# A change to a kernel

A Trainium2 kernel in Tile for eight cores. Each change is traced through the code before it is run; then its result is given, and at the end why.

## The inputs

From the reference program:

~~~python
D_MODEL = 1024
BATCH = 1
SEQ = 128
DEPTH = 1
DEC_BATCH = 1
DEC_SEQ = 1024
PAST_LEN = 128
GRID_W = 64
D_RNN = 1024
N_LRU_HEADS = 4
LRU_HEAD_DIM = D_RNN // N_LRU_HEADS
LRU_C = 8.0
CONV_W = 4
CONV_LEFT = 2
CONV_RIGHT = 1
D_FNET = 512
N_FNET_GROUPS = 8
FNET_GROUP_DIM = D_FNET // N_FNET_GROUPS
N_IN = 2 * D_RNN + D_FNET + 2 * D_MODEL
D_FF = ((8 * D_MODEL + 3 * 256 - 1) // (3 * 256)) * 256
EPS = 1e-6
kernel_name = "hybrid_rglru_fnet_diffusion_step"
_drawn_inputs = setup_float32
def setup_float32(seed: int = 0) -> dict:
    key = jax.random.key(0)
    ks = jax.random.split(key, 26)
    f32 = jnp.float32
    nrm = lambda k, s, sc: jax.random.normal(k, s, f32) * sc
    u = jax.random.uniform(ks[15], (DEPTH, 2, D_RNN), f32, minval=0.9, maxval=0.999)
    a0 = u ** (1.0 / LRU_C)
    lru_lambda = jnp.log(a0) - jnp.log1p(-a0)
    return {
        "x_prompt": nrm(ks[0], (BATCH, SEQ, D_MODEL), 1.0),
        "x_sample": nrm(ks[1], (DEC_BATCH, DEC_SEQ, D_MODEL), 1.0),
        "state_lru": nrm(ks[2], (DEC_BATCH, DEPTH, 2, D_RNN), 0.5),
        "c": nrm(ks[3], (DEC_BATCH, D_MODEL), 1.0),
        "c_ctx": nrm(ks[4], (D_MODEL,), 1.0),
        "norm1_g": 1.0 + nrm(ks[5], (DEPTH, D_MODEL), 0.02),
        "norm2_g": 1.0 + nrm(ks[6], (DEPTH, D_MODEL), 0.02),
        "ada_w": nrm(ks[7], (DEPTH, D_MODEL, 6 * D_MODEL), 0.02),
        "ada_b": nrm(ks[8], (DEPTH, 6 * D_MODEL), 0.02),
        "w_in": nrm(ks[9], (DEPTH, D_MODEL, N_IN), D_MODEL ** -0.5),
        "b_in": nrm(ks[10], (DEPTH, N_IN), 0.02),
        "conv_w": nrm(ks[11], (DEPTH, CONV_W, D_RNN), CONV_W ** -0.5),
        "conv_b": nrm(ks[12], (DEPTH, D_RNN), 0.02),
        "lru_wa": nrm(ks[13], (DEPTH, 2, N_LRU_HEADS, LRU_HEAD_DIM, LRU_HEAD_DIM), LRU_HEAD_DIM ** -0.5),
        "lru_ba": nrm(ks[14], (DEPTH, 2, D_RNN), 0.02),
        "lru_wx": nrm(ks[16], (DEPTH, 2, N_LRU_HEADS, LRU_HEAD_DIM, LRU_HEAD_DIM), LRU_HEAD_DIM ** -0.5),
        "lru_bx": nrm(ks[17], (DEPTH, 2, D_RNN), 0.02),
        "lru_lambda": lru_lambda,
        "w_lru_out": nrm(ks[18], (DEPTH, D_RNN, D_MODEL), D_RNN ** -0.5),
        "w_fnet_out": nrm(ks[19], (DEPTH, D_FNET, D_MODEL), D_FNET ** -0.5),
        "w_out": nrm(ks[20], (DEPTH, D_MODEL, D_MODEL), D_MODEL ** -0.5),
        "ffn_w_in": nrm(ks[21], (DEPTH, D_MODEL, 2 * D_FF), D_MODEL ** -0.5),
        "ffn_w_out": nrm(ks[22], (DEPTH, D_FF, D_MODEL), D_FF ** -0.5),
        "final_g": 1.0 + nrm(ks[23], (D_MODEL,), 0.02),
    }
def setup_float32(seed=0):
    import zlib
    import numpy as np
    out = dict(_drawn_inputs(seed))
    spreads = {}
    factors = {'norm1_g': 4.608, 'norm2_g': 7.801, 'lru_ba': 8.0, 'lru_bx': 7.469, 'final_g': 2.907}
    for name, (base, spread) in spreads.items():
        noise = np.random.default_rng([zlib.crc32(name.encode()), seed]).standard_normal(out[name].shape)
        drawn = base * np.exp(spread * noise) if base else spread * noise
        out[name] = __import__('jax').numpy.asarray(drawn.astype(out[name].dtype))
    for name, factor in factors.items():
        out[name] = (out[name] * factor).astype(out[name].dtype)
    return out
def setup_inputs():
    return {k: jnp.asarray(v).astype(jnp.bfloat16) for k, v in setup_float32(0).items()}
~~~

## The kernel

This version passes the check below.

~~~python
import ml_dtypes
import numpy as np
from concourse import mybir
import concourse.bass as bass
from concourse.libnrt import PhysicalAddress
from concourse.replica_groups import get_dma_mask_from_physical, logical_to_physical_core_id
AF = mybir.ActivationFunctionType
OP = mybir.AluOpType
F32 = mybir.dt.float32
BF = mybir.dt.bfloat16
GROUPS = [list(range(8))]
D = 1024
EPS = 1e-6
KB = 1024
def input_shard_spec():
    ch = ("core_a", "core_b", "hbm")
    hd = ("core_a", "core_b")
    return {
        "conv_w": (None, None, ch),
        "conv_b": (None, ch),
        "lru_wa": (None, None, hd, None, "hbm"),
        "lru_wx": (None, None, hd, None, "hbm"),
        "lru_ba": (None, None, ch),
        "lru_bx": (None, None, ch),
        "lru_lambda": (None, None, ch),
        "state_lru": (None, None, None, ch),
    }
def _constants():
    c = np.zeros((128, 9, 128), np.float64)
    n = np.arange(128)
    th = 2 * np.pi * np.outer(n, n) / 128
    c[:, 0] = np.cos(th)
    c[:, 1] = -np.sin(th)
    r, w8 = n // 8, n % 8
    th = 2 * np.pi * np.outer(r, r) / 16
    same = (w8[:, None] == w8[None, :])
    c[:, 2] = np.cos(th) * same
    c[:, 3] = -np.sin(th) * same
    d = np.arange(64)
    th = 2 * np.pi * np.outer(d, d) / 64
    co, si = np.cos(th), np.sin(th)
    for o in (0, 64):
        c[:64, 4, o:o + 64], c[64:, 4, o:o + 64] = co, si
        c[:64, 5, o:o + 64], c[64:, 5, o:o + 64] = -si, co
    for b in (0, 64):
        c[b:b + 64, 6, b:b + 64] = co
        c[b:b + 64, 7, b:b + 64] = si
    c[:, 8] = np.eye(128)
    return c.reshape(128, 1152).astype(ml_dtypes.bfloat16)
def _parity():
    m = np.zeros((8, 128, 2), np.float32)
    for r in range(8):
        o = (r % 2) * 64
        m[r, o:o + 64, 0] = (128 * 64) ** -0.5
        m[r, o:o + 64, 1] = 1.0 / 256.0
    return m
def _mask(arm, src, dst):
    base = arm.logical - arm.logical % 8
    return get_dma_mask_from_physical(*[logical_to_physical_core_id(base + r, arm.node_id_4) for r in (src, dst)])
def _target(arm, rank):
    r = arm.logical % 8
    pa = PhysicalAddress.from_phys(logical_to_physical_core_id(arm.logical - r + rank, arm.node_id_4), node_id=arm.node_id_4)
    return dict(pid=pa.pnc, routing_id=pa.rid, dma_engine_mask=_mask(arm, r, rank))
def kernel(tc, ins, outs):
    nc = tc.nc
    E = mybir.EngineType
    with tc.sbuf_pool(name="small", bufs=1) as S, tc.sbuf_pool(name="big", bufs=1) as B, \
            tc.psum_pool(name="ps", bufs=6) as PS, tc.psum_pool(name="ps2", bufs=2) as PS2, \
            nc.allow_non_contiguous_dma(reason="small strided loads"), \
            tc.manual_schedule():
        _body(tc, ins, outs, S, B, PS, PS2)
def _body(tc, ins, outs, S, B, PS, PS2):
    nc = tc.nc
    pe, act, dve, pool, sp = nc.tensor, nc.scalar, nc.vector, nc.gpsimd, nc.sync
    pid = nc.partition_id()
    half = pid % 2
    SYNC = mybir.DependencyInfo(mybir.DependencyClass.Sync, mybir.DependencyReason.DATA)
    def after(later, earlier):
        tc.add_manual_dep(later.ins, earlier.ins.name, SYNC, reason="keep the DMA queues short")
    def big(shape, dt, off, name, **kw):
        return B.tile(shape, dt, offset=off, name=name, **kw)
    def bank(shape, dt=F32):
        return PS.tile(shape, dt, name="mm")
    def sbank(shape, dt=F32):
        return PS2.tile(shape, dt, name="sm")
    WL, WO, WF, XT = 132 * KB, 148 * KB, 164 * KB, 172 * KB
    aXO = 36 * KB
    aDIR = 52 * KB
    aXR = aDIR + 27648
    aXC = aXR + 2336
    aXN = 88 * KB
    aW = aXN + 18432
    aG = aW + 9216
    aWX = aG + 9216
    aDG = aWX + 2048
    aFX = aDG + 1024
    M1 = S.tile([128, 8, 4], F32, name="M1")
    M2 = S.tile([128, 8, 8], F32, name="M2")
    xg = [big([128, 8, 2, 144], BF, aDIR + 4608 * h, "xg%d" % h) for h in range(4)]
    first = tc.collective(replica_groups=GROUPS, shared_outs=[M1[:]] + [x[:] for x in xg], sems=5)
    c = first.__enter__()
    one = S.tile([128, 1], F32, name="one")
    dve.memset(one[:], 1.0)
    brows = ins["b_in"][0].rearrange("(r p) -> r p", p=128)
    V1 = S.tile([32, 128], BF, name="V1")
    V2 = S.tile([32, 128], BF, name="V2")
    dve.memset(V1[:], 0.0)
    vrow, nrow = {}, [0, 0]
    def vload(key, src, n, w=0, eng=None):
        r = nrow[w]
        (eng or pool).dma_start(out=(V1, V2)[w][r:r + n, :], in_=src)
        vrow[key] = (w, r)
        nrow[w] += n
    warm = S.tile([128, 1], F32, name="warm")
    cc = S.tile([128, 2, 8], BF, name="cc")
    act.dma_start(out=cc[:, 0, :], in_=ins["c_ctx"].rearrange("(p k) -> p k", k=8))
    act.dma_start(out=cc[:, 1, :], in_=ins["c"][0].rearrange("(p k) -> p k", k=8))
    act.activation(warm[:], one[:], AF.Tanh)
    cst = S.tile([128, 9, 128], BF, name="cst")
    const_dram = nc.inline_tensor(_constants(), name="dft_table")
    par_dram = nc.inline_tensor(_parity(), name="parity_table")
    F128r, F128i, Ar, Ai, Bre, Bim, Dr, Di, ident = [cst[:, i, :] for i in range(9)]
    xo_s = big([128, D], BF, aXO, "xo_s")
    xo_p = big([128, D], BF, aXO + 2 * KB, "xo_p")
    dve.memset(xo_p[:], 0.0)
    xn = [big([128, 2, 144], BF, aXO + 4 * KB + 576 * h, "xn%d" % h) for h in range(4)]
    aw1 = big([128, 8, 256], BF, aXO + 7 * KB, "aw1")
    aw2 = big([128, 8, 512], BF, aDIR + 18432, "aw2")
    adar = ins["ada_w"][0].rearrange("(p k) n -> p k n", k=8)
    W = big([128, 8, 576], BF, aW, "W")
    winr = ins["w_in"][0].rearrange("(k p) n -> p k n", p=128)
    wax = big([128, 2, 2, 2, 128], BF, aWX, "wax")
    def load_w(c0, n, o):
        return sp.dma_start(out=W[:, :, o:o + n], in_=winr[:, :, bass.ds(c0, n)])
    sp.dma_start(out=xo_s[:], in_=ins["x_sample"][0, bass.ds(pid * 128, 128), :])
    sp.dma_start(out=xo_p[0:16], in_=ins["x_prompt"][0, bass.ds(pid * 16, 16), :])
    sp.dma_start(out=aw1[:], in_=adar[:, :, bass.ds(pid * 256, 256)])
    sp.dma_start(out=cst[:].rearrange("p a b -> p (a b)"), in_=const_dram[:, :])
    load_w(pid * 128, 128, 0)
    vload("g1", ins["norm1_g"][0].rearrange("(k p) -> k p", p=128), 8, eng=sp)
    vload("cw", ins["conv_w"][0], 4, eng=sp)
    vload("cb", ins["conv_b"][:, :], 1, eng=sp)
    vload("ba", ins["lru_ba"][0], 2, eng=sp)
    vload("bxg", ins["lru_bx"][0], 2, eng=sp)
    vload("lam", ins["lru_lambda"][0], 2, eng=sp)
    load_w(pid * 128 + 1024, 128, 128)
    ab = S.tile([128, 768], BF, name="ab")
    dve.memset(ab[:], 0.0)
    dve.memset(V2[:], 0.0)
    vload("st", ins["state_lru"][0, 0], 2, 1, sp)
    vload("by", brows[bass.ds(pid + 8, 1)], 1, 1, sp)
    vload("bga", brows[bass.ds(pid + 20, 1)], 1, 1, sp)
    vload("bgb", brows[bass.ds(pid + 28, 1)], 1, 1, sp)
    vload("g2", ins["norm2_g"][0].rearrange("(k p) -> k p", p=128), 8, 1, sp)
    vload("fg", ins["final_g"].rearrange("(k p) -> k p", p=128), 8, 1, sp)
    bfc = nrow[1]
    sp.dma_start(out=V2[bfc:bfc + 1, 0:64], in_=ins["b_in"][:, bass.ds(pid * 64 + 2048, 64)])
    sp.dma_start(out=ab[0:1, 256:768], in_=ins["ada_b"][:, bass.ds(pid * 512 + 2048, 512)])
    pm = S.tile([128, 2], F32, name="pm")
    sp.dma_start(out=pm[:], in_=par_dram[bass.ds(pid, 1)].rearrange("o p f -> (o p) f"))
    pool.dma_start(out=ab[0:1, 0:256], in_=ins["ada_b"][:, bass.ds(pid * 256, 256)])
    vload("bx", brows[bass.ds(pid, 1)], 1)
    ones = S.tile([1, 128], BF, name="ones")
    dve.memset(ones[:], 1.0)
    onesq = S.tile([128, 128], BF, name="onesq")
    dve.memset(onesq[:], 1.0)
    mh = S.tile([128, 1], F32, name="mh")
    dve.memset(mh[:], -0.5)
    qb = S.tile([128, 1], F32, name="qb")
    dve.memset(qb[:], 0.25)
    epst = S.tile([128, 1], F32, name="epst")
    dve.memset(epst[:], EPS)
    xr = big([128, 1158], BF, aXR, "xr")
    for o, n in ((0, 2), (130, 3), (1157, 1)):
        dve.memset(xr[:, o:o + n], 0.0)
    def rsqrt(dst, src):
        dve.tensor_scalar(dst, src, 1.0 / D, EPS, OP.mult, OP.add)
        pool.tensor_tensor(dst, dst, mh[0:dst.shape[0], 0:1].to_broadcast(list(dst.shape)), OP.pow)
    jA = big([128, 512], BF, aXO + 11 * KB, "jA")
    jD = big([128, 512], BF, aXO + 13 * KB, "jD")
    ss = S.tile([128, 4], F32, name="ss")
    rs = S.tile([128, 2], F32, name="rs")
    dve.memset(ss[:], 1.0)
    th = S.tile([128, 2, 8], F32, name="th")
    act.activation(th[:], cc[:], AF.Tanh, scale=0.5)
    cs = S.tile([128, 8, 2], BF, name="cs")
    cs32 = S.tile([128, 2, 8], F32, name="cs32")
    dve.scalar_tensor_tensor(cs32[:], th[:], 1.0, cc[:], OP.add, OP.mult)
    dve.tensor_scalar_mul(cs[:].rearrange("p k v -> p v k"), cs32[:], 0.5)
    for j, (x, m) in enumerate(((xo_s, 128), (xo_p, 16))):
        a, b = x[0:m, 0:512], x[0:m, 512:1024]
        act.activation(jA[0:m], a, AF.Square, accum_out=ss[0:m, j:j + 1])
        dve.scalar_tensor_tensor(jD[0:m], b, 1.0, b, OP.mult, OP.mult, accum_out=ss[0:m, 2 + j:3 + j])
    dve.tensor_add(ss[:, 0:2], ss[:, 0:2], ss[:, 2:4])
    rsqrt(rs[:], ss[:, 0:2])
    dgs = S.tile([128, 128], BF, name="dgs")
    dgp = S.tile([128, 16], BF, name="dgp")
    dve.tensor_scalar_mul(dgs[:], ident, rs[:, 0:1])
    dve.tensor_scalar_mul(dgp[:], ident[:, 0:16], rs[:, 1:2])
    def fill(n):
        ps = bank([128, 4, 128])
        for _ in range(n):
            pe.matmul(ps[:], onesq[:], onesq[:].unsqueeze(1).to_broadcast([128, 4, 128]), start=True, stop=True)
    fill(15)
    mod1 = S.tile([128, 4], F32, name="mod1")
    mod2 = S.tile([128, 8], F32, name="mod2")
    def ada(aw, ntn, o, mod):
        ps = sbank([128, ntn, 2])
        for nt in range(ntn):
            for kt in range(8):
                pe.matmul(ps[:, nt, :], aw[:, kt, nt * 128:(nt + 1) * 128], cs[:, kt, :], start=(kt == 0), stop=False)
            pe.matmul(ps[:, nt, :], ab[:, o + nt * 128:o + (nt + 1) * 128], onesq[:, 0:2], start=False, stop=True)
        dve.tensor_copy(mod[:], ps[:].rearrange("p a b -> p (a b)"))
    ada(aw1, 2, 0, mod1)
    for h in range(4):
        ps = bank([128, 2, 144])
        for j in range(2):
            k = h * 2 + j
            pe.matmul(ps[:, j, 16:144], xo_s[:, k * 128:(k + 1) * 128], dgs[:], start=True, stop=True)
            pe.matmul(ps[:, j, 0:16], xo_p[:, k * 128:(k + 1) * 128], dgp[:], start=True, stop=True)
        if h % 2 == 0:
            act.copy(xn[h][:], ps[:])
        else:
            dve.tensor_copy(xn[h][:], ps[:])
    VT = [S.tile([128, 32], F32, name="VT%d" % w) for w in range(2)]
    def vtrans(w):
        vps = sbank([128, 32], BF)
        pe.transpose(vps[:], (V1, V2)[w][:], ident[0:32, 0:32])
        dve.tensor_copy(VT[w][:], vps[:])
    def vcol(key, n=1, o=0):
        w, r = vrow[key]
        return VT[w][:, r + o:r + o + n]
    vtrans(0)
    fill(7)
    incs = []
    pairs = [(M1, mod1, "R p f -> S p R f")] + [(o, i, "R p k t -> S p R k t") for o, i in zip(xg, xn)]
    for k, (o, i, p) in enumerate(pairs):
        incs.append(c.remote_dma_broadcast_einops(o[:], i[:], remote_sem=c.sems[k], repeat=p))
    for k, (o, i, p) in enumerate(pairs):
        c.wait_inc(c.sems[k], incs[k], acquire=[o[:]])
    first.__exit__(None, None, None)
    bulk, chained = [], [True]
    def bulk_load(out, in_):
        i = sp.dma_start(out=out, in_=in_)
        if len(bulk) < 3:
            after(i, conv_done)
        depth = 3 if len(bulk) < 12 else 2
        if len(bulk) >= 3 and chained[0]:
            after(i, bulk[-depth])
        bulk.append(i)
        return i
    load_w(pid * 128 + 2560, 128, 256)
    diag = big([128, 4, 128], BF, aDG, "diag")
    for k in range(4):
        pool.tensor_scalar_mul(diag[:, k, :], ident, vcol("cw", 1, k))
    sq = S.tile([128, 6], F32, name="sq")
    act.activation(sq[:, 0:2], vcol("lam", 2), AF.Abs)
    act.activation(sq[:, 2:4], sq[:, 0:2], AF.Exp, scale=-1.0)
    act.activation(sq[:, 4:6], sq[:, 2:4], AF.Ln, bias=1.0)
    act.activation(warm[:], one[:], AF.Tanh)
    M1v = M1[:].rearrange("p r (n v) -> p v (r n)", v=2)
    M2v = M2[:].rearrange("p r (n v) -> p v (r n)", v=2)
    G1 = S.tile([128, 2, 8], F32, name="G1")
    sh = S.tile([128, 2, 8], F32, name="sh")
    for v in range(2):
        dve.scalar_tensor_tensor(G1[:, v, :], M1v[:, v, 8:16], 1.0, vcol("g1", 8), OP.add, OP.mult)
    modp = dve.tensor_copy(sh[:], M1v[:, :, 0:8])
    after(load_w(pid * 64 + 2048, 64, 512), modp)
    for g, nm in enumerate(("lru_wa", "lru_wx")):
        for kt, hv in ((0, half), (1, 1 - half)):
            sp.dma_start(out=wax[:, kt, :, g, :], in_=ins[nm][0, :, 0, bass.ds(hv * 128, 128)].rearrange("d k n -> k d n"))
    sp.dma_start(out=aw2[:], in_=adar[:, :, bass.ds(pid * 512 + 2048, 512)])
    xnT = big([128, 8, 1152], BF, aXN, "xnT")
    for k in range(8):
        for v, sl, dl in ((0, slice(0, 16), slice(0, 128)), (1, slice(16, 144), slice(128, 1152))):
            src = xg[k // 2][:, :, k % 2, sl]
            dst = xnT[:, k, dl].rearrange("p (r t) -> p r t", r=8)
            if k in (3, 5, 7) and v == 1:
                act.activation(dst, src, AF.Identity, scale=G1[:, v, k:k + 1], bias=sh[:, v, k:k + 1])
            else:
                dve.tensor_scalar(dst, src, G1[:, v, k:k + 1], sh[:, v, k:k + 1], OP.mult, OP.add)
    s2 = S.tile([128, 2], F32, name="s2")
    mx = S.tile([128, 2], F32, name="mx")
    dve.tensor_scalar(mx[:], vcol("lam", 2), -1.0, 0.0, OP.mult, OP.max)
    dve.tensor_add(mx[:], mx[:], sq[:, 4:6])
    dve.tensor_scalar_mul(s2[:], mx[:], -4.0)
    hb = S.tile([128, 4], F32, name="hb")
    dve.tensor_scalar_mul(hb[:], vcol("ba", 4), 0.5)
    CH = ((0, 128, 0), (128, 512, 1), (640, 512, 1))
    def zmm(t, ch):
        t0, n, v = ch
        ps = bank([128, n])
        for kt in range(8):
            pe.matmul(ps[:], W[:, kt, t * 128:(t + 1) * 128], xnT[:, kt, t0:t0 + n], start=(kt == 0), stop=(kt == 7))
        return ps
    pss = [bank([128, n]) for t0, n, v in CH]
    psy = [bank([128, n]) for t0, n, v in CH]
    def zpart(t, pp, *kts):
        for kt in kts:
            for (t0, n, v), ps in zip(CH, pp):
                pe.matmul(ps[:], W[:, kt, t * 128:(t + 1) * 128], xnT[:, kt, t0:t0 + n], start=(kt == 0), stop=(kt == 7))
    xoT = S.tile([128, 8, 144], BF, name="xoT")
    def own_t(k0, k1):
        ps = sbank([128, k1 - k0, 144])
        for k in range(k0, k1):
            pe.matmul(ps[:, k - k0, 16:144], xo_s[:, k * 128:(k + 1) * 128], ident, start=True, stop=True)
            pe.matmul(ps[:, k - k0, 0:16], xo_p[:, k * 128:(k + 1) * 128], ident[:, 0:16], start=True, stop=True)
        return ps
    for h in range(4):
        zpart(0, pss, 2 * h, 2 * h + 1)
        zpart(1, psy, h)
    for j, ((t0, n, v), ps) in enumerate(zip(CH, pss)):
        o = t0 + (2 if v == 0 else 5)
        if j == 1:
            act.activation(xr[:, o:o + n], ps[:], AF.Identity, bias=vcol("bx"))
        else:
            dve.tensor_scalar_add(xr[:, o:o + n], ps[:], vcol("bx"))
    xo = big([128, 1152], BF, aXC, "xc_own")
    xp = big([128, 1152], BF, aXC + 2304, "xc_partner")
    for j, (t0, n, v) in enumerate(CH):
        o = t0 + (0 if v == 0 else 3)
        ps = bank([128, n])
        for k in range(4):
            pe.matmul(ps[:], diag[:, k, :], xr[:, o + k:o + k + n], start=(k == 0), stop=(k == 3))
        if j == 1:
            act.activation(xo[:, t0:t0 + n], ps[:], AF.Identity, bias=vcol("cb"))
        else:
            conv_done = dve.tensor_scalar_add(xo[:, t0:t0 + n], ps[:], vcol("cb"))
    with tc.collective(replica_groups=GROUPS, shared_outs=[xp[:]], sems=1, stream="pair") as c:
        for arm in tc.SwitchCoreId([mybir.EngineType.Pool]):
            t = _target(arm, (arm.logical % 8) ^ 1)
            assert t["dma_engine_mask"].bit_count() == 16
            c.remote_dma(xp[:], xo[:], remote_sem=c.sems[0], **t)
        c.wait_inc(c.sems[0], 16, acquire=[xp[:]])
    wl = big([128, 8, D], BF, WL, "wl")
    wo = big([128, 8, D], BF, WO, "wo")
    wf = big([128, 4, D], BF, WF, "wf")
    wfr = ins["w_fnet_out"][0].rearrange("(k p) n -> p k n", p=128)
    wlr = ins["w_lru_out"][0].rearrange("(k p) n -> p k n", p=128)
    wor = ins["w_out"][0].rearrange("(k p) n -> p k n", p=128)
    after(load_w(pid * 128 + 3584, 128, 384), conv_done)
    for t, r, n in ((wf, wfr, 4), (wl, wlr, 8), (wo, wor, 8)):
        for k in range(0, n, 2):
            bulk_load(t[:, k:k + 2, :], r[:, k:k + 2, :])
    ffr = ins["ffn_w_in"][0].rearrange("(k p) (u n) -> p k u n", p=128, u=2)
    fin = []
    NG = (3, 3, 3, 3, 3, 3, 2, 2)
    G0 = (0, 3, 6, 9, 12, 15, 18, 20)
    def load_fin(g):
        w = NG[g] * 128
        t = big([128, 8, 2, w], BF, G0[g] * 4 * KB, "fin%d" % g)
        for u in range(2):
            for k in (0, 4):
                n = 4
                bulk_load(t[:, k:k + n, u, :], ffr[:, k:k + n, u, G0[g] * 128:G0[g] * 128 + w])
        fin.append(t)
    for g in range(3):
        load_fin(g)
    gy = big([128, 8, 144], BF, aG, "gy")
    gat = big([128, 8, 144], BF, aG + 2304, "gat")
    gbt = big([128, 8, 144], BF, aG + 4608, "gbt")
    ft = big([128, 8, 144], BF, aG + 6912, "ft")
    def split(tl, ch):
        t0, n, v = ch
        if v == 0:
            return tl[:, :, 0:16]
        s = (t0 - 128) // 128
        return tl[:, s:s + n // 128, 16:144]
    def tok(ap, ch):
        return ap.rearrange("p (s t) -> p s t", t=16 if ch[2] == 0 else 128)
    zpart(1, psy, 4, 5)
    vtrans(1)
    zpart(1, psy, 6, 7)
    zbh = S.tile([128, 2], F32, name="zbh")
    dve.tensor_scalar_mul(zbh[:], vcol("bga", 2), 0.5)
    yx = big([128, 1152], F32, aXO + 4 * KB, "yx")
    yw = big([128, 1152], F32, aXO + 9 * KB, "yw")
    for (t0, n, v), ps in zip(CH, psy):
        dve.tensor_scalar_add(yx[:, t0:t0 + n], ps[:], vcol("by"))
    A_, GI, Q_, MU = [], [], [], []
    for d in range(2):
        o = aDIR + d * 13824
        A_.append(big([128, 1152], F32, o, "A%d" % d))
        Q_.append(big([128, 1152], F32, o + 4608, "Q%d" % d))
        GI.append(big([128, 1152], BF, o + 9216, "GI%d" % d))
        MU.append(big([128, 1152], BF, o + 11520, "MU%d" % d))
    def lru_tanh(d):
        for ch in CH:
            t0, n, v = ch
            sl = slice(t0, t0 + n)
            for g in range(2):
                ps = bank([128, n])
                for kt, src in ((0, xo), (1, xp)):
                    pe.matmul(ps[:], wax[:, kt, d, g, :], src[:, sl], start=(kt == 0), stop=(kt == 1))
                dst = A_[d] if g == 0 else GI[d]
                act.activation(dst[:, sl], ps[:], AF.Tanh, scale=0.5, bias=hb[:, 2 * g + d:2 * g + d + 1])
    def lru_act(d):
        act.activation(A_[d][:], A_[d][:], AF.Exp, scale=s2[:, d:d + 1], bias=s2[:, d:d + 1])
    def lru_in(d):
        dve.scalar_tensor_tensor(GI[d][:], GI[d][:], 1.0, xo[:], OP.add, OP.mult)
    def lru_q(d):
        dve.tensor_mul(Q_[d][:], A_[d][:], A_[d][:])
    xfT = big([64, 1152], BF, aFX, "xfT")
    def fproj(ch):
        t0, n, v = ch
        ps = bank([64, n])
        for kt in range(8):
            pe.matmul(ps[:], W[:, kt, 512:576], xnT[:, kt, t0:t0 + n], start=(kt == 0), stop=(kt == 7))
        dve.tensor_scalar_add(xfT[:, t0:t0 + n], ps[:], VT[1][0:64, bfc:bfc + 1])
    for k0, k1 in ((0, 3), (3, 6), (6, 8)):
        dve.tensor_copy(xoT[:, k0:k1, :], own_t(k0, k1)[:])
    fproj(CH[0])
    dve.tensor_mul(yw[:], yx[:], yx[:])
    dve.tensor_scalar(yw[:], yw[:], 0.044715, 1.0, OP.mult, OP.add)
    dve.tensor_mul(yw[:], yw[:], yx[:])
    pool.tensor_scalar_mul(yx[:], yx[:], 0.5)
    lru_tanh(0)
    ada(aw2, 4, 256, mod2)
    with tc.collective(replica_groups=GROUPS, shared_outs=[M2[:]], sems=1) as c:
        inc = c.remote_dma_broadcast_einops(M2[:], mod2[:], remote_sem=c.sems[0], repeat="R p f -> S p R f")
        c.wait_inc(c.sems[0], inc, acquire=[M2[:]])
    lru_act(0)
    lru_in(0)
    lru_q(0)
    lru_tanh(1)
    lru_act(1)
    xfs = big([128, 8, 64], BF, XT, "xfs")
    VTs = big([128, 16, 8, 8], BF, XT + KB, "VTs")
    U = big([128, 8, 2, 128], BF, XT + 3 * KB, "U")
    xfp = S.tile([128, 64], BF, name="xfp")
    VTp = S.tile([128, 128], BF, name="VTp")
    fproj(CH[1])
    lru_q(1)
    fproj(CH[2])
    ps_a1 = zmm(2, CH[1])
    def scan(d):
        dve.tensor_mul(GI[d][:], MU[d][:], GI[d][:])
        for sl, h0 in ((slice(0, 128), 0.0), (slice(128, 1152), vcol("st", 1, d))):
            a, b = A_[d][:, sl], GI[d][:, sl]
            if d == 1:
                a, b = a[:, ::-1], b[:, ::-1]
            dve.tensor_tensor_scan(b, a, b, h0, OP.mult, OP.add)
    def gate(t, tl, ch, ps):
        act.activation(split(tl, ch), tok(ps[:], ch), AF.Tanh, scale=0.5, bias=zbh[:, t - 2:t - 1])
    psx = sbank([128, 9, 64], BF)
    pe.transpose(psx[:, 8, :], xfT[:, 0:128], ident[0:64, 0:64])
    for j in range(8):
        pe.transpose(psx[:, j, :], xfT[:, 128 + j:1152:8], ident[0:64, 0:64])
    act.activation(MU[0][:], Q_[0][:], AF.Sqrt, scale=-0.25, bias=qb[:])
    act.activation(MU[1][:], Q_[1][:], AF.Sqrt, scale=-0.25, bias=qb[:])
    ps_a0 = zmm(2, CH[0])
    ps_a2 = zmm(2, CH[2])
    scan(0)
    lru_in(1)
    act.activation(yw[:], yw[:], AF.Tanh, scale=0.7978845608028654)
    act.copy(xfs[:], psx[:, 0:8, :])
    act.copy(xfp[:], psx[:, 8, :])
    gate(2, gat, CH[1], ps_a1)
    gate(2, gat, CH[0], ps_a0)
    yb = big([128, 1152], BF, aXO + 14 * KB - 512, "yb")
    pool.tensor_mul(yw[:], yw[:], yx[:])
    pool.tensor_add(yb[:], yw[:], yx[:])
    psv = sbank([128, 128])
    pe.matmul(psv[0:64, :], xfp[:], F128r, start=True, stop=True)
    pe.matmul(psv[64:128, :], xfp[:], F128i, start=True, stop=True)
    for h in range(2):
        ps = bank([128, 4, 128])
        for k in range(4):
            pe.matmul(ps[0:64, k, :], xfs[:, h * 4 + k, :], Ar, start=True, stop=True)
            pe.matmul(ps[64:128, k, :], xfs[:, h * 4 + k, :], Ai, start=True, stop=True)
        act.copy(VTs[:, :, :, h * 4:h * 4 + 4].rearrange("p r w j -> p j r w"),
                 ps[:].rearrange("p j (r w) -> p j r w", w=8))
    act.copy(VTp[:], psv[:])
    gate(2, gat, CH[2], ps_a2)
    gate(3, gbt, CH[0], zmm(3, CH[0]))
    B2 = cst[:, 4:6, :].rearrange("p a b -> p (a b)")
    for h in range(4):
        ps = bank([128, 2, 2, 128])
        for k in range(2):
            q = h * 2 + k
            pe.matmul(ps[:, k].rearrange("p a b -> p (a b)"),
                      VTs[:, 2 * q:2 * q + 2, :, :].rearrange("p r w j -> p (r w j)"), B2, start=True, stop=True)
        act.copy(U[:, h * 2:h * 2 + 2], ps[:])
    psp = sbank([128, 128])
    pe.matmul(psp[:], Bre, VTp[:], start=True, stop=True)
    act.activation(ft[:, :, 0:16], psp[:].rearrange("p (s t) -> p s t", t=16), AF.Copy, scale=pm[:, 0:1])
    gate(3, gbt, CH[1], zmm(3, CH[1]))
    scan(1)
    st_out = S.tile([128, 2], BF, name="st_out")
    dve.tensor_copy(st_out[:, 0:1], GI[0][:, 127:128])
    dve.tensor_copy(st_out[:, 1:2], GI[1][:, 0:1])
    dve.tensor_add(GI[0][:], GI[0][:], GI[1][:])
    dve.tensor_mul(gy[:, :, 0:16], yb[:, 0:128].rearrange("p (s t) -> p s t", t=16),
                   GI[0][:, 0:128].rearrange("p (s t) -> p s t", t=16))
    dve.tensor_mul(gy[:, :, 16:144], yb[:, 128:1152].rearrange("p (s t) -> p s t", t=128),
                   GI[0][:, 128:1152].rearrange("p (s t) -> p s t", t=128))
    for h in range(2):
        ps = bank([128, 4, 128])
        for k in range(4):
            q = h * 4 + k
            pe.matmul(ps[:, k, :], U[:, q, 0, :], Dr, start=True, stop=False)
            pe.matmul(ps[:, k, :], U[:, q, 1, :], Di, start=False, stop=True)
        if h:
            dve.tensor_scalar_mul(ft[:, h * 4:h * 4 + 4, 16:144], ps[:], pm[:, 1:2])
        else:
            act.activation(ft[:, h * 4:h * 4 + 4, 16:144], ps[:], AF.Copy, scale=pm[:, 1:2])
    gate(3, gbt, CH[2], zmm(3, CH[2]))
    act.activation(warm[:], one[:], AF.Sqrt)
    mr = S.tile([128, 8, 144], BF, name="mr")
    gar = S.tile([128, 8, 144], BF, name="gar")
    gbr = S.tile([128, 8, 144], BF, name="gbr")
    fr = S.tile([128, 8, 144], BF, name="fr")
    str_ = S.tile([128, 8, 2], BF, name="str_")
    order = ((gar, gat), (mr, gy), (fr, ft), (gbr, gbt))
    with tc.collective(replica_groups=GROUPS, shared_outs=[o[:] for o, i in order] + [str_[:]], sems=5) as c:
        incs = []
        for k, (o, i) in enumerate(order):
            incs.append(c.remote_dma_broadcast_einops(o[:], i[:], remote_sem=c.sems[k], rearrange="R p S t -> S p R t"))
        last = c.last_trigger
        incs.append(c.remote_dma_broadcast_einops(str_[:], st_out[:], remote_sem=c.sems[4], repeat="R p f -> S p R f"))
        for k, (o, i) in enumerate(order):
            c.wait_inc(c.sems[k], incs[k], acquire=[o[:]])
        c.wait_inc(c.sems[4], incs[4], acquire=[str_[:]])
    chained[0] = False
    for g in range(3, 8):
        load_fin(g)
        if g == 3:
            after(bulk[-4], last)
    fout = big([128, 22, D], BF, 88 * KB, "fout")
    for q in range(2):
        for k0 in range(0, 22, 4):
            k1 = min(k0 + 4, 22)
            bulk_load(fout[:, k0:k1, q * 512:(q + 1) * 512],
                      ins["ffn_w_out"][0, k0 * 128:k1 * 128, q * 512:(q + 1) * 512].rearrange("(k p) n -> p k n", p=128))
    EX = S.tile([128, 4, 8, 144], BF, name="EX")
    tmp2 = S.tile([128, 2, 8], F32, name="tmp2")
    for v in range(2):
        pool.tensor_scalar_add(tmp2[:, v, :], M2v[:, v, 16:24], 1.0)
        pool.tensor_mul(tmp2[:, v, :], tmp2[:, v, :], vcol("g2", 8))
    for e in range(4):
        for v, sl in ((0, slice(0, 16)), (1, slice(16, 144))):
            src = tmp2[:, v, :] if e == 2 else M2v[:, v, e * 8:(e + 1) * 8]
            n = sl.stop - sl.start
            pool.tensor_copy(EX[:, e, :, sl], src.unsqueeze(2).to_broadcast([128, 8, n]))
    gate1, shift2, scale2, gate2 = [EX[:, e] for e in range(4)]
    mb = big([128, 8, 144], BF, XT, "mb")
    mixin = big([128, 8, 144], BF, XT + 2304, "mixin")
    frp = big([128, 4, 144], BF, XT + 4608, "frp")
    G3 = ((0, 3), (3, 6), (6, 8))
    def colmm(lhs_fn, rhs_fn, nk, n0, n1, width=144):
        ps = bank([128, n1 - n0, width])
        for nt in range(n0, n1):
            for k in range(nk):
                pe.matmul(ps[:, nt - n0, :], lhs_fn(k, nt), rhs_fn(k), start=(k == 0), stop=(k == nk - 1))
        return ps
    def colmm_k(lhs_fn, rhs_fn, nk, groups, width=144):
        pss = [bank([128, n1 - n0, width]) for f, n0, n1 in groups]
        for k in range(nk):
            for (f, n0, n1), ps in zip(groups, pss):
                for nt in range(n0, n1):
                    pe.matmul(ps[:, nt - n0, :], lhs_fn(f, k, nt), rhs_fn(k), start=(k == 0 and nt == n0), stop=(k == nk - 1 and nt == n1 - 1))
        return pss
    pas = [colmm(lambda k, nt: wl[:, k, nt * 128:(nt + 1) * 128], lambda k: mr[:, k, :], 8, n0, n1) for n0, n1 in G3]
    fr2 = fr[:].rearrange("p (k two) t -> p k two t", two=2)
    dve.tensor_add(frp[:], fr2[:, :, 0, :], fr2[:, :, 1, :])
    for (n0, n1), pa in zip(G3, pas):
        dve.scalar_tensor_tensor(mixin[:, n0:n1, :], gar[:, n0:n1, :], 1.0, pa[:], OP.add, OP.mult)
    for n0, n1 in G3:
        pb = colmm(lambda k, nt: wf[:, k, nt * 128:(nt + 1) * 128], lambda k: frp[:, k, :], 4, n0, n1)
        dve.scalar_tensor_tensor(mb[:, n0:n1, :], gbr[:, n0:n1, :], 1.0, pb[:], OP.add, OP.mult)
        dve.tensor_add(mixin[:, n0:n1, :], mixin[:, n0:n1, :], mb[:, n0:n1, :])
    x1 = big([128, 8, 144], F32, WL, "x1")
    h2 = big([128, 8, 144], BF, WL + 4608, "h2")
    x1s = big([128, 8, 144], BF, WL + 13248, "x1s")
    xs = big([128, 8, 144], BF, XT, "xs")
    T1 = 80
    parts = ((0, T1), (T1, 144))
    R1 = S.tile([128, 144], F32, name="R1")
    def wo_mm(h, n0):
        c0, c1 = parts[h]
        return colmm_k(lambda f, k, nt: wo[:, k, nt * 128:(nt + 1) * 128], lambda k: mixin[:, k, c0:c1], 8,
                       ((0, n0, n0 + 4),), c1 - c0)[0]
    def x1_part(h, n0, ps):
        c0, c1 = parts[h]
        ns = slice(n0, n0 + 4)
        dve.scalar_tensor_tensor(x1[:, ns, c0:c1], ps[:], 0.5, gate1[:, ns, c0:c1], OP.mult, OP.mult)
        dve.tensor_add(x1[:, ns, c0:c1], x1[:, ns, c0:c1], xoT[:, ns, c0:c1])
        act.activation(x1s[:, ns, c0:c1], x1[:, ns, c0:c1], AF.Square)
    def sumsq(h):
        c0, c1 = parts[h]
        ps = sbank([128, c1 - c0])
        for k in range(8):
            pe.matmul(ps[:], onesq[:], x1s[:, k, c0:c1], start=(k == 0), stop=(k == 7))
        act.activation(R1[:, c0:c1], ps[:], AF.Sqrt, scale=1.0 / D, bias=epst[:])
    def xs_part(h, n0):
        c0, c1 = parts[h]
        ns = slice(n0, n0 + 4)
        dve.tensor_mul(xs[:, ns, c0:c1], x1[:, ns, c0:c1], scale2[:, ns, c0:c1])
    def h2_part(h):
        c0, c1 = parts[h]
        dve.reciprocal(R1[:, c0:c1], R1[:, c0:c1])
        for k0 in (0, 2, 4, 6):
            ks = slice(k0, k0 + 2)
            dve.tensor_mul(h2[:, ks, c0:c1], xs[:, ks, c0:c1], R1[:, c0:c1].unsqueeze(1).to_broadcast([128, 2, c1 - c0]))
            dve.tensor_add(h2[:, ks, c0:c1], h2[:, ks, c0:c1], shift2[:, ks, c0:c1])
    x1_part(0, 0, wo_mm(0, 0))
    x1_part(0, 4, wo_mm(0, 4))
    wb0, wb1 = wo_mm(1, 0), wo_mm(1, 4)
    xs_part(0, 0)
    xs_part(0, 4)
    sumsq(0)
    x1_part(1, 0, wb0)
    h2_part(0)
    x1_part(1, 4, wb1)
    fill(8)
    actt = big([128, 22, 144], BF, WL + 6912, "actt")
    ya = [[big([T1, 8, 512], BF, WO + 8 * KB * q, "ya0%d" % q) for q in range(2)]]
    def ffn(g, c0, c1, both):
        w = NG[g]
        lf = lambda u, k, nt: fin[g][:, k, u, nt * 128:(nt + 1) * 128]
        rf = lambda k: h2[:, k, c0:c1]
        if both:
            pu, pv = colmm_k(lf, rf, 8, ((0, 0, w), (1, 0, w)), c1 - c0)
        else:
            pu, = colmm_k(lf, rf, 8, ((0, 0, w),), c1 - c0)
            pv, = colmm_k(lf, rf, 8, ((1, 0, w),), c1 - c0)
        return w, pu, pv
    def swiglu(g, c0, c1, w, pu, pv):
        su = big([128, 3, 144], BF, WF + 4608, "su", bufs=2)
        act.activation(su[:, 0:w, c0:c1], pu[:], AF.Silu)
        dve.tensor_mul(actt[:, G0[g]:G0[g] + w, c0:c1], su[:, 0:w, c0:c1], pv[:])
    f0 = ffn(0, 0, T1, True)
    sumsq(1)
    act.activation(warm[:], one[:], AF.Silu)
    f1 = ffn(1, 0, T1, False)
    xs_part(1, 0)
    xs_part(1, 4)
    h2_part(1)
    swiglu(0, 0, T1, *f0)
    swiglu(1, 0, T1, *f1)
    for g in range(2):
        swiglu(g, T1, 144, *ffn(g, T1, 144, g == 0))
    for y in ya[0]:
        pool.memset(y[:], 0.0)
    for g in range(2, 8):
        swiglu(g, 0, 144, *ffn(g, 0, 144, False))
        if g == 3:
            dfg = big([128, 8, 128], BF, 14 * KB, "dfg")
            for k in range(8):
                pool.tensor_scalar_mul(dfg[:, k, :], ident, vcol("fg", 1, k))
            ya.append([big([144 - T1, 8, 512], BF, (24 + 8 * q) * KB, "ya1%d" % q) for q in range(2)])
            for y in ya[1]:
                pool.memset(y[:], 0.0)
    act.activation(warm[:], one[:], AF.Sqrt)
    ps = sbank([16, 128], BF)
    sto = S.tile([128, 2, 8], BF, name="sto")
    pool.tensor_copy(sto[:], str_[:].rearrange("p r d -> p d r"))
    pe.transpose(ps[:], sto[:].rearrange("p d r -> p (d r)"), ident)
    stt = S.tile([16, 128], BF, name="stt")
    dve.tensor_copy(stt[:], ps[:])
    sp.dma_start(out=outs[2][0, 0].rearrange("d (r p) -> (d r) p", p=128), in_=stt[:])
    x2 = big([128, 8, 144], F32, 0, "x2")
    x2s = big([128, 8, 144], BF, 4608, "x2s")
    x2b = big([128, 8, 144], BF, 6912, "x2b")
    ys = [[big([c1 - c0, 512], BF, 9216 + (2 * h + q) * KB, "ys%d%d" % (h, q)) for q in range(2)]
          for h, (c0, c1) in enumerate(parts)]
    def project(h, n0, n1):
        c0, c1 = parts[h]
        return colmm_k(lambda f, k, nt: fout[:, k, nt * 128:(nt + 1) * 128], lambda k: actt[:, k, c0:c1], 22,
                       ((0, n0, n1),), c1 - c0)[0]
    def residual(h, n0, n1, ps):
        c0, c1 = parts[h]
        ns = slice(n0, n1)
        if h == 0:
            dve.tensor_mul(x2[:, ns, c0:c1], ps[:], gate2[:, ns, c0:c1])
            dve.tensor_add(x2b[:, ns, c0:c1], x2[:, ns, c0:c1], x1[:, ns, c0:c1])
        else:
            for k in range(n0, n1):
                dve.scalar_tensor_tensor(x2b[:, k, c0:c1], ps[:, k - n0, :], M2v[:, 1, 24 + k:25 + k], x1[:, k, c0:c1],
                                         OP.mult, OP.add)
        act.activation(x2s[:, ns, c0:c1], x2b[:, ns, c0:c1], AF.Square)
    def finish_part(h):
        c0, c1 = parts[h]
        m = c1 - c0
        pt = [bank([m, 4, 128]) for _ in range(2)]
        pr = sbank([m, 1])
        for k in range(8):
            pe.matmul(pr[:], x2s[:, k, c0:c1], onesq[:, 0:1], start=(k == 0), stop=(k == 7))
        R2 = S.tile([128, 1], F32, name="R2", bufs=2)
        act.activation(R2[0:m], pr[:], AF.Sqrt, scale=1.0 / D, bias=epst[0:m])
        dve.reciprocal(R2[0:m], R2[0:m])
        for k in range(8):
            pe.matmul(pt[k // 4][:, k % 4, :], x2b[:, k, c0:c1], dfg[:, k, :], start=True, stop=True)
        act.activation(ys[h][0][:].rearrange("p (a b) -> p a b", b=128), pt[0][:], AF.Copy, scale=R2[0:m])
        dve.tensor_scalar_mul(ys[h][1][:].rearrange("p (a b) -> p a b", b=128), pt[1][:], R2[0:m])
        for arm in tc.SwitchCoreId([mybir.EngineType.Pool]):
            r = arm.logical % 8
            n = sum(_mask(arm, k, 0).bit_count() for k in range(8))
            for q in range(2):
                c.remote_dma(ya[h][q][:, r], ys[h][q][:], remote_sem=c.sems[2 * h + q], **_target(arm, 0))
            if r == 0:
                for q in range(2):
                    c.wait_inc(c.sems[2 * h + q], n, acquire=[ya[h][q][:]])
    outr = outs[1][0].rearrange("(r t) (q d) -> q t r d", t=128, q=2)
    outp = outs[0][0].rearrange("(r t) (q d) -> q t r d", t=16, q=2)
    with tc.collective(replica_groups=GROUPS, shared_outs=[y[:] for z in ya for y in z], sems=4, stream="tail") as c:
        residual(0, 0, 4, project(0, 0, 4))
        residual(0, 4, 8, project(0, 4, 8))
        ps = project(1, 0, 2)
        finish_part(0)
        residual(1, 0, 2, ps)
        for q in range(2):
            sp.dma_start(out=outr[q, 0:T1 - 16], in_=ya[0][q][16:T1])
            sp.dma_start(out=outp[q], in_=ya[0][q][0:16])
        for n0, n1 in ((2, 4), (4, 6), (6, 7), (7, 8)):
            residual(1, n0, n1, project(1, n0, n1))
        finish_part(1)
        for q in range(2):
            sp.dma_start(out=outr[q, T1 - 16:128], in_=ya[1][q][:])
~~~

## The check

Each version is built for the chip and then run in the instruction-level simulator with its race detector on. The run must end, and the outputs must be finite and agree with the reference within bounds. A version can fail by a data race, a semaphore race, a deadlock, NaN or inf, wrong values, a read of memory that it has not written, or a refusal by the build. The simulator fills memory that was never written with NaN and refuses most reads of bytes that still belong to an earlier tile. Tile gives a tile its slot at its first write; tiles of one tag take their slots in the order in which the code first writes them, while other ready work may be reordered; a deadlock over slots is found when the kernel is built. The race detector takes semaphore waits and drains, with what follows from them, as order. Queue order serves between TensorE's matmuls and transposes, except in the row-tile case below; on another engine it does not order a compute instruction's write after an earlier compute instruction's read, whatever the distance. It also counts as data races, when nothing orders them, two engines on one PSUM bank and 32-partition quadrant, reads included; two matmuls from different row tiles of one tiling mode into one bank and quadrant; and two Pool instructions in which different Q7 cores both read or both write the same 16 partitions, the cores being counted from each operand's start partition. A wait on an engine's compute instruction covers its earlier compute instructions. Most reads of SBUF or PSUM bytes last written under another tensor's name are refused, padding included.

## Change 1, to the kernel above

~~~diff
--- before.py
+++ after.py
@@ -94,10 +94,12 @@
     aWX = aG + 9216
     aDG = aWX + 2048
     aFX = aDG + 1024
-    M1 = S.tile([128, 8, 4], F32, name="M1")
     M2 = S.tile([128, 8, 8], F32, name="M2")
-    xg = [big([128, 8, 2, 144], BF, aDIR + 4608 * h, "xg%d" % h) for h in range(4)]
-    first = tc.collective(replica_groups=GROUPS, shared_outs=[M1[:]] + [x[:] for x in xg], sems=5)
+    XK = ((0, 1), (1, 2), (2, 4), (4, 6), (6, 8))
+    XS = [(k1 - k0) * 144 + 8 * (k0 == 0) for k0, k1 in XK]
+    xg = [big([128, 8, XS[i]], BF, aDIR + 16 * sum(XS[:i]), "xg%d" % i) for i in range(5)]
+    M1 = xg[0][:, :, 144:152].bitcast(F32)
+    first = tc.collective(replica_groups=GROUPS, shared_outs=[x[:] for x in xg], sems=5)
     c = first.__enter__()
     one = S.tile([128, 1], F32, name="one")
     dve.memset(one[:], 1.0)
@@ -123,9 +125,9 @@
     xo_s = big([128, D], BF, aXO, "xo_s")
     xo_p = big([128, D], BF, aXO + 2 * KB, "xo_p")
     dve.memset(xo_p[:], 0.0)
-    xn = [big([128, 2, 144], BF, aXO + 4 * KB + 576 * h, "xn%d" % h) for h in range(4)]
+    xn = [big([128, XS[i]], BF, aXO + 4 * KB + 2 * sum(XS[:i]) + 16 * (i > 0), "xn%d" % i) for i in range(5)]
     aw1 = big([128, 8, 256], BF, aXO + 7 * KB, "aw1")
-    aw2 = big([128, 8, 512], BF, aDIR + 18432, "aw2")
+    aw2 = big([128, 8, 512], BF, aDIR + 18560, "aw2")
     adar = ins["ada_w"][0].rearrange("(p k) n -> p k n", k=8)
     W = big([128, 8, 576], BF, aW, "W")
     winr = ins["w_in"][0].rearrange("(k p) n -> p k n", p=128)
@@ -202,7 +204,7 @@
         for _ in range(n):
             pe.matmul(ps[:], onesq[:], onesq[:].unsqueeze(1).to_broadcast([128, 4, 128]), start=True, stop=True)
     fill(15)
-    mod1 = S.tile([128, 4], F32, name="mod1")
+    mod1 = xn[0][:, 144:152].bitcast(F32)
     mod2 = S.tile([128, 8], F32, name="mod2")
     def ada(aw, ntn, o, mod):
         ps = sbank([128, ntn, 2])
@@ -210,7 +212,7 @@
             for kt in range(8):
                 pe.matmul(ps[:, nt, :], aw[:, kt, nt * 128:(nt + 1) * 128], cs[:, kt, :], start=(kt == 0), stop=False)
             pe.matmul(ps[:, nt, :], ab[:, o + nt * 128:o + (nt + 1) * 128], onesq[:, 0:2], start=False, stop=True)
-        dve.tensor_copy(mod[:], ps[:].rearrange("p a b -> p (a b)"))
+        dve.tensor_copy(mod, ps[:].rearrange("p a b -> p (a b)"))
     ada(aw1, 2, 0, mod1)
     for h in range(4):
         ps = bank([128, 2, 144])
@@ -218,10 +220,11 @@
             k = h * 2 + j
             pe.matmul(ps[:, j, 16:144], xo_s[:, k * 128:(k + 1) * 128], dgs[:], start=True, stop=True)
             pe.matmul(ps[:, j, 0:16], xo_p[:, k * 128:(k + 1) * 128], dgp[:], start=True, stop=True)
-        if h % 2 == 0:
-            act.copy(xn[h][:], ps[:])
+        if h == 0:
+            act.copy(xn[0][:, 0:144], ps[:, 0, :])
+            act.copy(xn[1][:], ps[:, 1, :])
         else:
-            dve.tensor_copy(xn[h][:], ps[:])
+            (dve.tensor_copy if h % 2 else act.copy)(xn[h + 1][:], ps[:].rearrange("p j t -> p (j t)"))
     VT = [S.tile([128, 32], F32, name="VT%d" % w) for w in range(2)]
     def vtrans(w):
         vps = sbank([128, 32], BF)
@@ -233,10 +236,9 @@
     vtrans(0)
     fill(7)
     incs = []
-    pairs = [(M1, mod1, "R p f -> S p R f")] + [(o, i, "R p k t -> S p R k t") for o, i in zip(xg, xn)]
-    for k, (o, i, p) in enumerate(pairs):
-        incs.append(c.remote_dma_broadcast_einops(o[:], i[:], remote_sem=c.sems[k], repeat=p))
-    for k, (o, i, p) in enumerate(pairs):
+    for k, (o, i) in enumerate(zip(xg, xn)):
+        incs.append(c.remote_dma_broadcast_einops(o[:], i[:], remote_sem=c.sems[k], repeat="R p f -> S p R f"))
+    for k, o in enumerate(xg):
         c.wait_inc(c.sems[k], incs[k], acquire=[o[:]])
     first.__exit__(None, None, None)
     bulk, chained = [], [True]
@@ -258,13 +260,14 @@
     act.activation(sq[:, 2:4], sq[:, 0:2], AF.Exp, scale=-1.0)
     act.activation(sq[:, 4:6], sq[:, 2:4], AF.Ln, bias=1.0)
     act.activation(warm[:], one[:], AF.Tanh)
-    M1v = M1[:].rearrange("p r (n v) -> p v (r n)", v=2)
+    M1v = M1.rearrange("p r (n v) -> p v r n", v=2)
     M2v = M2[:].rearrange("p r (n v) -> p v (r n)", v=2)
     G1 = S.tile([128, 2, 8], F32, name="G1")
     sh = S.tile([128, 2, 8], F32, name="sh")
     for v in range(2):
-        dve.scalar_tensor_tensor(G1[:, v, :], M1v[:, v, 8:16], 1.0, vcol("g1", 8), OP.add, OP.mult)
-    modp = dve.tensor_copy(sh[:], M1v[:, :, 0:8])
+        dve.scalar_tensor_tensor(G1[:, v, :].rearrange("p (r n) -> p r n", n=2), M1v[:, v, 4:8, :], 1.0,
+                                 vcol("g1", 8).rearrange("p (r n) -> p r n", n=2), OP.add, OP.mult)
+    modp = dve.tensor_copy(sh[:].rearrange("p v (r n) -> p v r n", n=2), M1v[:, :, 0:4, :])
     after(load_w(pid * 64 + 2048, 64, 512), modp)
     for g, nm in enumerate(("lru_wa", "lru_wx")):
         for kt, hv in ((0, half), (1, 1 - half)):
@@ -273,7 +276,9 @@
     xnT = big([128, 8, 1152], BF, aXN, "xnT")
     for k in range(8):
         for v, sl, dl in ((0, slice(0, 16), slice(0, 128)), (1, slice(16, 144), slice(128, 1152))):
-            src = xg[k // 2][:, :, k % 2, sl]
+            i = [i for i, (k0, k1) in enumerate(XK) if k0 <= k < k1][0]
+            o = (k - XK[i][0]) * 144
+            src = xg[i][:, :, o + sl.start:o + sl.stop]
             dst = xnT[:, k, dl].rearrange("p (r t) -> p r t", r=8)
             if k in (3, 5, 7) and v == 1:
                 act.activation(dst, src, AF.Identity, scale=G1[:, v, k:k + 1], bias=sh[:, v, k:k + 1])
@@ -407,15 +412,16 @@
         for kt in range(8):
             pe.matmul(ps[:], W[:, kt, 512:576], xnT[:, kt, t0:t0 + n], start=(kt == 0), stop=(kt == 7))
         dve.tensor_scalar_add(xfT[:, t0:t0 + n], ps[:], VT[1][0:64, bfc:bfc + 1])
-    for k0, k1 in ((0, 3), (3, 6), (6, 8)):
-        dve.tensor_copy(xoT[:, k0:k1, :], own_t(k0, k1)[:])
+    for k0, k1 in ((0, 3), (3, 6)):
+        act.copy(xoT[:, k0:k1, :], own_t(k0, k1)[:])
     fproj(CH[0])
+    act.copy(xoT[:, 6:8, :], own_t(6, 8)[:])
     dve.tensor_mul(yw[:], yx[:], yx[:])
     dve.tensor_scalar(yw[:], yw[:], 0.044715, 1.0, OP.mult, OP.add)
     dve.tensor_mul(yw[:], yw[:], yx[:])
     pool.tensor_scalar_mul(yx[:], yx[:], 0.5)
     lru_tanh(0)
-    ada(aw2, 4, 256, mod2)
+    ada(aw2, 4, 256, mod2[:])
     with tc.collective(replica_groups=GROUPS, shared_outs=[M2[:]], sems=1) as c:
         inc = c.remote_dma_broadcast_einops(M2[:], mod2[:], remote_sem=c.sems[0], repeat="R p f -> S p R f")
         c.wait_inc(c.sems[0], inc, acquire=[M2[:]])
~~~

### Trace

1. The hunks in order.
   - Buffers: `M1` leaves pool `S` and becomes an F32 view of `xg[0][:, :, 144:152]`. `xg` goes from four tiles to five (`XK`, `XS`), and `shared_outs` lists only `xg`, with `sems=5`.
   - `xn` becomes five tiles at new offsets; `aw2` moves to `aDIR + 18560`.
   - `mod1` becomes an F32 view of `xn[0][:, 144:152]`, and `ada` takes an AP.
   - The `xn` evacuation splits h=0 in two.
   - The broadcast loop covers five tile pairs with one pattern.
   - `M1v` and `sh` get 4-D views, and `G1` a 3-D one.
   - The `xnT` source index is recomputed.
   - The `xoT` copies move to ScalarE, the third after `fproj(CH[0])`; the second `ada` call passes `mod2[:]`.

2. Space of `xg`. `XS` is 152, 144, 288, 288, 288, which sums to 1160. A tile takes 8·XS·2 = 16·XS bytes: 2432, 2304, 4608, 4608, 4608. Offsets past `aDIR` are 0, 2432, 4736, 9344, 13952, and the end is 18560, which is exactly the new `aw2` start. `aw2` takes 8·512·2 = 8192 bytes and ends at 26752, below `aXR` at 27648. All offsets are multiples of 32. No overlap appears among tiles live together.

3. Space of `xn`. Sizes in bytes are 304, 288, 576, 576, 576. Offsets past `aXO + 4 KB` are 0; 304+16 = 320; 592+16 = 608; 1168+16 = 1184; 1744+16 = 1760. Does the 304-byte tile, padded to 320, run into `xn[1]`? It ends at 320, where `xn[1]` begins. The last tile ends at 2336, so 6432 past `aXO`, and `aw1` begins at 7168. The 16 added bytes are exactly that padding.

4. The bitcast views. `xg[0]` has row step 152 bf16, which is 76 F32 words, and offset 144 is byte 288, a multiple of 4. `M1` is thus [128, 8, 4] with steps 76 and 1. `mod1` is [128, 4] at byte 288 of each row. The Trainium skill's SBUF page asks that an operand start at a multiple of its element size; 288 meets that for fp32. The printed lines do not show how `bitcast` treats a sliced AP, but every step divides evenly.

5. Who writes `xn[0]` before it is sent? `ada(aw1, 2, 0, mod1)` writes elements 144..151 on VectorE, and `act.copy(xn[0][:, 0:144], ps[:, 0, :])` writes 0..143 on ScalarE. Together they cover all 152, under the tile's own name. The byte ranges are disjoint, so the two engines have no conflict, and the broadcast of `xn[0][:]` depends on both writes through the tile's access history.

6. The other evacuations. For h=0, `xn[1]` takes `ps[:, 1, :]`, k=1. For h=1, `xn[2]` takes k=2,3 on VectorE; h=2 gives `xn[3]` on ScalarE; h=3 gives `xn[4]` on VectorE. `ps` rearranged to `p (j t)` is contiguous, 288 fp32 in one bank. Each bank is read by one engine after its matmuls, so no second engine meets it.

7. Broadcast and semaphores. k runs 0..4, each with `c.sems[k]`, its own `incs[k]`, and `acquire=[o[:]]` for that tile. Five semaphores meet five transfers, one stream each, with none shared. Pattern "R p f -> S p R f" puts [128, f] into slot R of [128, 8, f]; f equals `XS[i]` on both sides.

8. Could the payload be damaged by travelling as bf16? Source and destination have the same dtype, so no cast occurs and the bytes move as they are. The low half of an F32 word can look like a bf16 NaN. Every arithmetic reader uses the F32 view (`M1v`), and the slices into `xnT` stop at 144, so no instruction evaluates those halves as bf16. Whether a finiteness check looks at the copy itself is not printed; this remains a residual risk.

9. `G1` and `sh`. Before, `M1v[:, v, 8:16]` was flat index r·2+n, so r = 4..7. Now `M1v[:, v, 4:8, :]` is [128, 4, 2] with steps 76 and 2, offset 4·76 + v, the same elements in the same order. `vcol("g1", 8)` and the output are split as (r n), n=2: G1 entry 0 takes r=4, n=0; entry 7 takes r=7, n=1. `sh` copies [128, 2, 4, 2], three free dims on both sides. Values agree.

10. `xnT` index by hand. k=0: i=0, o=0, elements 0..143, clear of the mod columns. k=1: i=1, o=0. k=3: i=2, o=144, sample slice 160..288. k=7: i=4, o=144, same slice, ending at 288, the tile's width. Destinations are unchanged.

11. Later tiles over the new layout. `A0` 0..4608, `Q0` 4608..9216, `GI0` 9216..11520, `MU0` 11520..13824, `A1` 13824..18432, `Q1` 18432..23040. New overlaps: `Q0` with the tail of `xg[1]`, `GI0` with that of `xg[2]`, `A1` with that of `xg[3]`, and `Q1` with the last 128 bytes of `xg[4]`. Is any `xg` read after those writes? The `xnT` loop is the last reader, and the `lru_*` writes come from matmuls that need `xo`, itself built from `xnT`; Tile tracks the overlapping releases besides. `M1` is last read before the `xnT` loop, so its move out of `S` shortens no lifetime. `yx` overlays `xn` as before, behind the send.

12. The `xoT` hunk. `own_t` gives [128, 3, 144] fp32, 1728 bytes, in tag "sm" with two slots. Could the third wait for ever? PE issues own_t(0,3), own_t(3,6), `fproj(CH[0])`, then own_t(6,8), which needs the first slot. ScalarE frees it with the first copy, whose only new need is that matmul. `fproj` takes an "mm" slot that VectorE's first `xo` add releases, and that precedes its own add in VectorE order. `lru_tanh(0)` and `ada(aw2, ...)` follow all three copies, so the chain has no loop. ScalarE may read PSUM and write bf16 to SBUF, and plain copy is in every table set according to the Trainium skill's page on activation LUTs. The reader in `x1_part` now has a cross-engine dependency, which Tile orders.

13. `ada` parameter: `mod1` is an AP and `mod2[:]` is an AP; `mod2[:]` stays the tile for the second broadcast. No stale use of `mod1[:]` or `M1[:]` remains in the printed code.

14. Weighing: sizes, indices, semaphores and slots all close. The riskiest new access is the F32 `M1` view of `xg[0]`, closed by the wait with `acquire=[o[:]]` and by the full writing of `xn[0]`. What remains open is a finiteness check on the bf16 copy, or a builder refusal of the view. The forecast is a pass.

Verdict before the run: it passes the check (chance of passing: 77 in 100).

### Result

The version produced NaN or inf.

~~~text
concourse.bass_interp.WorkerFailure: Worker process crashed during simulation: 5 (exit code 1), 8 (exit code 1)
Worker 5 raised bass_rust.NonfiniteError: xn0_138 has 2 nan elements, 0.010279605263157894%
(The other workers' errors are in this exception's `raised`, and on stderr.)
~~~

## Trying a fix

Step 8 left this open: 2 of `xn0`'s 128·152 = 19456 bf16 elements are NaN, the reported 0.0102796 percent; low halves of fp32 `mod1` words read as bf16 by the send are the likely source. The repair sends each value as two finite bf16 parts, in the same eight columns.

~~~diff
--- before.py
+++ after.py
@@ -99,5 +99,5 @@
     XS = [(k1 - k0) * 144 + 8 * (k0 == 0) for k0, k1 in XK]
     xg = [big([128, 8, XS[i]], BF, aDIR + 16 * sum(XS[:i]), "xg%d" % i) for i in range(5)]
-    M1 = xg[0][:, :, 144:152].bitcast(F32)
+    M1 = S.tile([128, 8, 4], F32, name="M1")
     first = tc.collective(replica_groups=GROUPS, shared_outs=[x[:] for x in xg], sems=5)
     c = first.__enter__()
@@ -205,5 +205,5 @@
             pe.matmul(ps[:], onesq[:], onesq[:].unsqueeze(1).to_broadcast([128, 4, 128]), start=True, stop=True)
     fill(15)
-    mod1 = xn[0][:, 144:152].bitcast(F32)
+    mod1 = S.tile([128, 4], F32, name="mod1")
     mod2 = S.tile([128, 8], F32, name="mod2")
     def ada(aw, ntn, o, mod):
@@ -214,5 +214,7 @@
             pe.matmul(ps[:, nt, :], ab[:, o + nt * 128:o + (nt + 1) * 128], onesq[:, 0:2], start=False, stop=True)
         dve.tensor_copy(mod, ps[:].rearrange("p a b -> p (a b)"))
-    ada(aw1, 2, 0, mod1)
+    ada(aw1, 2, 0, mod1[:])
+    dve.tensor_copy(xn[0][:, 144:148], mod1[:])
+    dve.scalar_tensor_tensor(xn[0][:, 148:152], xn[0][:, 144:148], -1.0, mod1[:], OP.mult, OP.add)
     for h in range(4):
         ps = bank([128, 2, 144])
@@ -261,5 +263,6 @@
     act.activation(sq[:, 4:6], sq[:, 2:4], AF.Ln, bias=1.0)
     act.activation(warm[:], one[:], AF.Tanh)
-    M1v = M1.rearrange("p r (n v) -> p v r n", v=2)
+    dve.tensor_add(M1[:], xg[0][:, :, 144:148], xg[0][:, :, 148:152])
+    M1v = M1[:].rearrange("p r (n v) -> p v r n", v=2)
     M2v = M2[:].rearrange("p r (n v) -> p v (r n)", v=2)
     G1 = S.tile([128, 2, 8], F32, name="G1")
~~~

All 152 columns of `xn[0]` now hold converted finite bf16 values, and no bitcast remains. The sum in `M1` restores about 16 significant bits. `M1` and `mod1` return to pool `S`, whose total matches the passing kernel, and the merged five-stream broadcast stays. Tile orders the added VectorE instructions by their tiles. What remains is a fault that the early stop hid, perhaps in the moved `xoT` copies; that risk looks small. Chance of passing: 88 in 100.

The patched version passed the check.

The run confirms that the check accepts `xn[0]` once `mod1` travels as two bf16 parts; nothing was run on a chip. The patch cures the fault that the check reports: the copied elements are now converted finite values. It serves the check alone, for a plain copy of the F32 bytes would have reached the receivers unchanged. It gives up the exact F32 modulation values and the two bitcast views, puts `M1` and `mod1` back in pool `S`, and adds three VectorE instructions. The merged transfer stays, and the printed code shows no other such place.

## Why change 1 failed

The message points to the rule: elements must be finite where a transfer such as this broadcast reads the tile under its float dtype, here bf16. The transfer reads `i[:]`, the whole bf16 tile. Before change 1, `M1` and `mod1` were F32 tiles and travelled as F32.

Only the checker objects, and nothing in the printed code gives a chip cause to: source and destination have one dtype, so the transfer is no cast, and the words are used only through the F32 view.

The trace in hindsight. Step 8 stood at the cause and left it: it claimed that "no instruction evaluates those halves as bf16" and called the rest "a residual risk". Yet the broadcast, which step 7 had already listed, takes as its source `i[:]` the whole bf16 tile `xn[0]`. The forecast then went as if finiteness were tested only where arithmetic happens, although the check lists "NaN or inf" as a failure apart from "wrong values".

No rate was formed. `mod1` is [128, 4], hence 512 F32 words per core, and with random bits about 1 low half in 258 is a NaN pattern, so a hit on at least one of eight cores was nearly certain. Step 14 weighed that as a small leftover. Step 4 checked alignment of the view but not what its bytes mean under the tile's own dtype.

The patched version passed, so no second fault was hidden in the parts of change 1 that it keeps. The two bitcast views are gone from it, so that run does not test them. The layout sums of steps 2 and 3 recount correctly.

To carry over. When F32 data is packed into a bf16 tile through `.bitcast(F32)`, list every instruction that reads the tile under its bf16 dtype, transfers included, and count how many low halves can look like NaN or inf; under this checker they can count as nonfinite even if nothing computes with them.
